# A change to a kernel

A Trainium2 kernel in Tile. Each change is traced through the code before it is run; then its result is given, and at the end why.

## The inputs

From the reference program:

~~~python
D_MODEL = 1024
BATCH = 1
SEQ = 1024
DEPTH = 1
DEC_BATCH = 8
DEC_SEQ = 8
PAST_LEN = 8192
PAGE_SIZE = 128
D_FF = 2816
POOL_WINDOWS = (2, 4, 8, 16)
N_POOL_GROUPS = 4
POOL_WIDTH = D_MODEL
POOL_GROUP = POOL_WIDTH // N_POOL_GROUPS
POOL_HIST = 16 - 1
SSD_EXPAND = 2
D_INNER = SSD_EXPAND * D_MODEL
SSD_HEAD_DIM = 64
N_SSD_HEADS = D_INNER // SSD_HEAD_DIM
N_SSD_GROUPS = 4
HEADS_PER_GROUP = N_SSD_HEADS // N_SSD_GROUPS
D_STATE = 128
CONV_WIDTH = 4
BC_DIM = N_SSD_GROUPS * D_STATE
CONV_DIM = D_INNER + 2 * BC_DIM
CHUNK = 128
N_BRANCHES = 2
IN_PROJ_DIM = POOL_WIDTH + D_INNER + CONV_DIM + N_SSD_HEADS + N_BRANCHES * D_MODEL
EPS = 1e-6
kernel_name = 'hybrid_pool_ssd_macaron_step'
~~~

The reference program's inputs, by name, type and shape:

~~~text
x_prompt: float32 [1, 1024, 1024]
x_sample: float32 [8, 8, 1024]
state_pool: float32 [1, 8, 15, 1024]
state_conv: float32 [1, 8, 3, 3072]
state_ssm: float32 [1, 8, 32, 64, 128]
norm_ffn1: float32 [1, 1024]
ffn1_w_in: float32 [1, 1024, 5632]
ffn1_w_out: float32 [1, 2816, 1024]
norm_mix: float32 [1, 1024]
w_in: float32 [1, 1024, 8224]
pool_w_group: float32 [1, 4, 256, 256]
pool_scale: float32 [1, 1024]
pool_w_out: float32 [1, 1024, 1024]
conv_w: float32 [1, 4, 3072]
conv_b: float32 [1, 3072]
dt_bias: float32 [1, 32]
a_log: float32 [1, 32]
d_skip: float32 [1, 32]
ssd_norm: float32 [1, 2048]
ssd_w_out: float32 [1, 2048, 1024]
w_o: float32 [1, 1024, 1024]
norm_ffn2: float32 [1, 1024]
ffn2_w_in: float32 [1, 1024, 5632]
ffn2_w_out: float32 [1, 2816, 1024]
norm_final: float32 [1024]
~~~

## The kernel

This version passes the check below. Parts that the changes do not touch are left out, as marked.

~~~python
from contextlib import ExitStack
import concourse.bass as bass
import concourse.tile as tile
from concourse import mybir
from concourse.masks import make_identity
from concourse._compat import with_exitstack
F32 = mybir.dt.float32
F32R = mybir.dt.float32r
I32 = mybir.dt.int32
AF = mybir.ActivationFunctionType
ALU = mybir.AluOpType
P = 128
D = 1024
KD = D // P
# ... lines 15 to 17 left out
NB, NT = 8, 8
NS = NB * NT
EPS = 1e-6
HIST = 15
CH = 128
NH, NG, HPG, HD, DS = 32, 4, 8, 64, 128
# ... lines 24 to 26 left out
HALVES = (0, 1)
NTOK = (512, 576)
PIECES = (((0, 512),), ((0, 288), (288, 576)), ((0, 256),), ((256, 576),))
HALF_OF = (0, 1, 1, 1)
NPAIR = (256, 288)
N_ACT, N_BIG, N_PD = 58, 3, 4
N_RAW, N_W = 6, 3
N_FX, N_S, N_PDF = 16, 4, 6
# ... lines 35 to 48 stand in the diff
F_Y = 0.5
X1_AT = 4.0
T_AT, T_PACE = (2.0, 2.0, 25.0, 2.0), 1.5
TURN_AT, CONST_AT = 60.0, 40.0
# ... lines 53 to 58 stand in the diff
    tc: tile.TileContext,
    x_prompt, x_sample, state_pool, state_conv, state_ssm,
    norm_ffn1, ffn1_w_in, ffn1_w_out, norm_mix, w_in, pool_w_group, pool_scale, pool_w_out,
    conv_w, conv_b, dt_bias, a_log, d_skip, ssd_norm, ssd_w_out, w_o,
    norm_ffn2, ffn2_w_in, ffn2_w_out, norm_final,
    c_tri, c_strict, c_tri_s, c_strict_s, c_bsel, c_invcnt,
    y_prompt, y_sample, new_pool_p, new_conv_p, new_ssm_p, new_pool_s, new_conv_s, new_ssm_s,
):
    nc = tc.nc
    V, S, T, G = nc.vector, nc.scalar, nc.tensor, nc.gpsimd
    dma = nc.sync.dma_start
    cp = ctx.enter_context(tc.tile_pool(name="const", bufs=1))
    sp = ctx.enter_context(tc.tile_pool(name="work", bufs=2))
    dp = ctx.enter_context(tc.tile_pool(name="dram", bufs=1, space=bass.MemoryType.DRAM))
    uid = [0]
    def nm(s):
        uid[0] += 1
        return f"{s}_{uid[0]}"
    def act(shape=(P, 576), dt=F32, name="a"):
        return sp.tile(list(shape), dt, tag="act", bufs=N_ACT, name=nm(name))
    stage = {}
    def open_stage(name, npd):
        st = ExitStack()
        stage["p"] = st.enter_context(tc.tile_pool(name=name, bufs=2))
        stage["ps"] = st.enter_context(tc.tile_pool(name=name + "_psum", bufs=8, space=bass.MemoryType.PSUM))
        stage["npd"], stage["name"] = npd, name
        return st
    def big(dt=F32, name="b"):
        return stage["p"].tile([P, 4, 576], dt, tag="big", bufs=N_BIG, name=nm(name))
    def small(shape, name="s", bufs=2, dt=F32, pool=None):
        return (pool or stage["p"]).tile(list(shape), dt, tag=name, bufs=bufs, name=nm(name))
    def fx(dt=F32, name="x"):
        if stage["name"] == "mix":
            return act((P, 576), dt, name)
        return stage["p"].tile([P, FXW], dt, tag="fx", bufs=N_FX, name=nm(name))
    def psum(tag="ps", name="ps"):
        npd = stage["npd"]
        return stage["ps"].tile([P, 512], F32, tag=tag, bufs=npd if tag == "pd" else 8 - npd, name=nm(name))
    pe = [0.0]
    chains = []
    class Chain:
        def __init__(self, gen, delay):
            self.gen, self.due, self.done = gen, pe[0] + delay, False
        def step(self):
            try:
                self.due = pe[0] + (next(self.gen) or 0.0)
            except StopIteration:
                self.done = True
                chains.remove(self)
    def start(gen, delay=0.0):
        c = Chain(gen, delay)
        chains.append(c)
        return c
# ... lines 112 to 120 left out
    def finish(c):
        while not c.done:
            c.step()
# ... lines 124 to 149 left out
    i_gm = row_vec(norm_mix[0], KD)
# ... lines 151 to 167 left out
        pt = psum("ps", "prow")
# ... lines 169 to 194 left out
        for hh in range(2):
# ... lines 196 to 202 left out
    xspill = [[dp.tile([P, NTOK[h]], F32, tag=f"xs{h}_{m}", name=f"xspill{h}_{m}") for m in range(KD)] for h in HALVES]
    accd = [[dp.tile([P, NTOK[h]], F32, tag=f"ac{h}_{m}", name=f"accd{h}_{m}") for m in range(KD)] for h in HALVES]
    TOK = ((0, 512), (512, 1088))
# ... lines 206 to 208 left out
    convd, zd, ddd, gd = (rows_of(a, b) for a, b in (("cv", 24), ("zd", 16), ("dd", KD), ("gd", 16)))
    dtd_ = rows_of("dtr", 1, p=NH)[0]
    acs_d = [dp.tile([4, NH, CH], F32, tag=f"acsd{h}", name=f"acsd{h}") for h in HALVES]
    acs_sd = dp.tile([NH, NS], F32, tag="acssd", name="acssd")
# ... lines 213 to 227 left out
        for ps_, (W, lo_) in enumerate(((Wh, False), (Wh, True), (Wl, False))):
# ... lines 229 to 235 left out
    def dense(w, rk0, nk, c0, xs, tag="pd", name="pd"):
        out = banks(xs, tag, name)
        for kb in range(0, nk, 4):
            n4 = min(4, nk - kb)
            wh, wl = load_w(w, rk0 + kb, n4, c0)
            for kk in range(n4):
                products(out, wh, wl, kk, slice(0, P), xs, kb + kk, nk)
                tick()
        return out
    def dense2(w, rk0, c0, xs, tags=("pd", "pd"), name="pd"):
        wh, wl = load_w(w, rk0, 2, c0, 2 * P)
        for j in range(2):
            out = banks(xs, tags[j], name)
            for k in range(2):
                products(out, wh, wl, k, slice(j * P, (j + 1) * P), xs, k, 2)
            yield out
            tick()
    def split(src, hi, lo, scale=1.0):
        S.activation(hi, src, AF.Identity, scale=scale)
        if isinstance(scale, float) and scale == 1.0:
            V.tensor_tensor(lo, src, hi.bitcast(F32), op=ALU.subtract)
        else:
            V.scalar_tensor_tensor(lo, src, scale, hi.bitcast(F32), op0=ALU.mult, op1=ALU.subtract)
    def newton(ss, fr):
        r, t = fr
        V.tensor_scalar(r.bitcast(I32), ss.bitcast(I32), -0.5, 1597463007.0, op0=ALU.mult, op1=ALU.add)
        V.tensor_scalar_mul(ss, ss, -0.5)
        for _ in range(3):
            V.tensor_tensor(t, r, r, op=ALU.mult)
            V.tensor_tensor(t, t, ss, op=ALU.mult)
            V.scalar_tensor_tensor(r, t, 1.5, r, op0=ALU.add, op1=ALU.mult)
    def squares(s, x):
        N = x.free_size()
        if not s:
            s.append(act((P, N), name="ssq"))
            S.activation(s[0], x, AF.Square)
        else:
# ... lines 273 to 279 stand in the diff
            sums = []
            for i, x in enumerate(tiles):
                squares(sums, x)
# ... lines 283 to 289 stand in the diff
            mm(pt[:n, c : c + 1], s[:, c * P : c * P + n], ones[:, 0:1])
        sm = small((P, 3, 5), "rsm", 2, pool=sp)
        v = sm[:, 2, :nch]
        if h == 1:
            G.memset(sm[:, 2, 4:5], 1.0)
        V.tensor_scalar(sm[:, 2, :4], pt[:, :4], 1.0 / count, EPS, op0=ALU.mult, op1=ALU.add)
# ... lines 296 to 302 stand in the diff
        tr(pt[:nch, :P], sm[:, 0, :nch], ident)
        rt = act((P, P), name="rt")
        S.copy(rt[:nch], pt[:nch, :P])
        dma(rd[:nch], rt[:nch])
        r = act((P, N), name="r")
        dma(r, rd.rearrange("c p -> (c p)")[:N].partition_broadcast(P))
        yield R_WAIT
        out.append(r)
        yield 1.5
    def func(out, pts, h, f, scale=1.0):
        for pt, (a, b) in zip(pts, PIECES[h]):
            S.activation(out[:, a:b], pt[:, : b - a], f, scale=scale)
    def wino_weights(w, ka, kb, nk, ca, cb, raws=None):
# ... lines 316 to 318 left out
        def add(a, b, op, name):
            t = stage["p"].tile([P, 4 * P], F32, tag="wsum", bufs=N_S, name=nm(name))[:, : nk * P]
            with tc.high_priority(hp[0]):
                G.tensor_tensor(t, a, b, op=op)
            return t
        def parts(a):
            wh, wl = (sp.tile([P, 4 * P], F32R, tag=t, bufs=N_W, name=nm(t))[:, : nk * P] for t in ("wh", "wl"))
            with tc.high_priority(hp[0]):
                S.activation(wh, a, AF.Copy)
                V.tensor_tensor(wl, a, wh.bitcast(F32), op=ALU.subtract)
            return wh.rearrange("p (k c) -> p k c", c=P), wl.rearrange("p (k c) -> p k c", c=P)
# ... lines 330 to 395 left out
    def ffn_in(wi, ff, xs):
        out = {}
        def after(p, i, bk):
            h = xs[i][0]
            n = NPAIR[h]
            A, B, C = (b[:, :n] if b is not None else None for b in bk)
            if p == "1":
                t = fx(name="t")
                out[i] = o = {"g": fx(name="g"), "t1": t[:, :n], "t5": t[:, :n], "t2": t[:, n : 2 * n]}
                S.copy(o["t1"], A)
                return
            o = out[i]
            g1, g2 = o["g"][:, :n], o["g"][:, n : 2 * n]
            if p == "2":
                V.tensor_tensor(g1, B, o["t1"], op=ALU.add)
                S.activation(g1, g1, AF.Silu)
            elif p == "6":
                S.copy(o["t2"], A)
            elif p == "5":
                S.copy(o["t5"], C)
            elif p == "7":
                V.tensor_tensor(o["t5"], A, o["t5"], op=ALU.add)
            elif p == "3":
                V.tensor_tensor(g2, C, o["t2"], op=ALU.add)
                S.activation(g2, g2, AF.Silu)
            else:
                V.tensor_tensor(g1, g1, A, op=ALU.mult)
                G.tensor_tensor(g2, g2, o["t5"], op=ALU.mult)
                dma(hdram[h][ff], o["g"][:, : 2 * n])
        wino(wino_weights(wi, 0, 4, 4, ff * P, FF + ff * P), 4, xs, after)
    def ffn_in_plain(wi, ff, x):
        h = x[0]
        g = fx(name="g")
        pg, pu = banks([x], "pd", "pg")[0], banks([x], "pd", "pu")[0]
# ... lines 430 to 436 left out
        for pt, (a, b) in zip(pu, PIECES[h]):
# ... lines 438 to 456 left out
    def ffn(wi, wo, prep, after, half=None, sums=None):
# ... lines 458 to 466 left out
        for h in HALVES:
            N = NTOK[h]
            parts = [], []
# ... lines 470 to 477 left out
            xt = []
            for ms in ((0, 1),) + tuple((m,) for m in range(2, KD)):
# ... lines 480 to 487 left out
                for m, pts in zip(ms, po):
                    x_ = fx(name="x")
# ... lines 490 to 508 left out
    def load_x(h, out):
        N = NTOK[h]
# ... lines 511 to 513 left out
        for src, _, c in blocks:
# ... lines 515 to 524 left out
        for i, (_, c0, c) in enumerate(blocks):
# ... lines 526 to 536 left out
        for i, (_, c0, c) in enumerate(blocks):
# ... lines 538 to 542 left out
        hi, lo, xn = [None] * KD, [None] * KD, [None] * KD
        for k in range(KD):
# ... lines 545 to 547 left out
            x = fx(name="xn") if k >= 4 else act((P, 576), name="xn")
            a, b = act((P, 576), F32R, "hi"), act((P, 576), F32R, "lo")
            g = cols[:, i_g1 + k : i_g1 + k + 1]
            S.activation(x[:, :512], pt, AF.Copy, scale=g)
            V.tensor_scalar_mul(a[:, :512], pt, g)
            if h == 1:
                ps_ = pq[:, k * NS : (k + 1) * NS]
                S.activation(x[:, 512:N], ps_, AF.Copy, scale=g)
                V.tensor_scalar_mul(a[:, 512:N], ps_, g)
            (G if k % 2 else V).tensor_tensor(b[:, :N], x[:, :N], a[:, :N].bitcast(F32), op=ALU.subtract)
            hi[k], lo[k], xn[k] = a, b, x
            yield 0.9
        out.append((h, hi, lo, xn))
    def turn_x(h):
        for q in range(2):
            x = [fx(name="xr") for _ in range(4)]
            for src, c0, c in blocks_of(h):
                t = fx(name="xin2")
                dma(t[:c, :512], src[:, q * 512 : (q + 1) * 512])
                yield 4.0
                pt = psum("ps", "ptr")
                for k in range(4):
                    tr(pt[:, k * P : k * P + c], t[:c, k * P : (k + 1) * P], ident[:c, :c])
                for k in range(4):
                    (V.tensor_copy if k % 2 else S.copy)(x[k][:, c0 : c0 + c], pt[:, k * P : k * P + c])
# ... lines 573 to 588 stand in the diff
            if keep == "dram":
                dma(xnd[k], x[:, :N])
            hi.append(a)
            lo.append(b)
            xn.append(x)
            yield pace
        out.append((h, hi, lo, xn))
    wi1 = ffn1_w_in[0]
# ... lines 597 to 603 stand in the diff
    prep1[0][0].step()
    for kb in (0, 4):
        for c0 in (0, FF):
            ahead[kb, c0] = load_w(wi1, kb, 4, c0)
    prep1[1][0].step()
    def turn():
        for h in HALVES:
            yield from turn_x(h)
# ... lines 612 to 614 left out
    ffn(wi1, ffn1_w_out[0], prep1, after1, sums=sums1)
    W = w_in[0]
    def proj_pair(ca, cb, off, done, halves=HALVES, weights=None):
        xs = [(h, XM[h]) for h in halves]
        tiles = {}
        def after(p, i, bk):
            h = xs[i][0]
            n = NPAIR[h]
            A, B, C = (b[:, :n] if b is not None else None for b in bk)
            if p == "1":
                tiles[i] = fx(name="ra"), fx(name="rb")
            ra, rb = tiles[i]
            f, l = slice(off, off + n), slice(off + n, off + 2 * n)
            if p == "1":
                S.copy(rb[:, l], A)
            elif p == "2":
                V.tensor_tensor(ra[:, f], B, rb[:, l], op=ALU.add)
            elif p == "6":
                S.copy(rb[:, f], A)
            elif p == "5":
                S.copy(rb[:, l], C)
            elif p == "7":
                V.tensor_tensor(rb[:, l], A, rb[:, l], op=ALU.add)
            elif p == "3":
                V.tensor_tensor(ra[:, l], C, rb[:, f], op=ALU.add)
            else:
                S.copy(rb[:, f], A)
                done(h, ra, rb)
        wino(wino_weights(W, 0, 4, 4, ca, cb), 4, xs, after)
    def plain_in(x):
        h, N = x[0], NTOK[x[0]]
        pd = dense(W, 0, KD, OFF_DT, [x], name="pdt")[0]
        d = fx(name="dfm")[:NH]
        for pt, (a, b) in zip(pd, PIECES[h]):
# ... lines 649 to 663 left out
    def gate_pair(j, halves=HALVES):
        proj_pair(OFF_G0 + j * P, OFF_G0 + (j + 1) * P, 0, whole(AF.Tanh, 0.5, gd[j], gd[j + 1]), halves)
    def conv_pair(a, b, hist, st, i):
        raw0 = {}
        def conv(h, ct, raw, i):
# ... lines 669 to 680 left out
            parts = [(t[:, :512], lambda j: raw[:, j : j + 512])]
            if h == 1:
                parts.append((t[:, 512:N].rearrange("p (b t) -> p b t", t=NT), lambda j: raws[:, :, j : j + NT]))
            for o, f in parts:
                S.activation(o, f(0), AF.Identity, bias=cols[:, i_cb + ct : i_cb + ct + 1],
                             scale=cols[:, i_cw[0] + ct : i_cw[0] + ct + 1])
# ... lines 687 to 730 left out
    def u_pair(k0, sin, ost):
        w = 2 << (k0 // 2)
        raw0 = {}
        def mean(h, k, raw):
# ... lines 735 to 753 left out
            cur, curs = raw, raws
            sh = 1
            while sh < w:
# ... lines 757 to 764 left out
                cur = nx
                sh *= 2
                yield C_PACE
            dd = fx(name="dd")
            V.scalar_tensor_tensor(dd[:, :512], cur[:, HIST : HIST + 512], 1.0 / w, raw[:, HIST : HIST + 512],
                                   op0=ALU.mult, op1=ALU.subtract)
            if h == 0:
                V.tensor_tensor(dd[:, : w - 1], cur[:, HIST : HIST + w - 1], invcnt[:, : w - 1], op=ALU.mult)
                V.tensor_tensor(dd[:, : w - 1], dd[:, : w - 1], raw[:, HIST : HIST + w - 1], op=ALU.subtract)
            else:
                V.scalar_tensor_tensor(dd[:, 512:N].rearrange("p (b t) -> p b t", t=NT), curs[:, :, HIST:], 1.0 / w,
                                       raws[:, :, HIST:], op0=ALU.mult, op1=ALU.subtract)
            dma(ddd[k][:, slice(*TOK[h])], dd[:, :N])
        def done(h, ra, rb):
            def both():
                yield from mean(h, k0, ra)
                yield from mean(h, k0 + 1, rb)
            ends.append(start(both()))
        proj_pair(OFF_U + k0 * P, OFF_U + (k0 + 1) * P, HIST, done)
    def pool_in():
# ... lines 785 to 789 left out
            sin.append(t)
        return sin, [fx(name="ost")[:79] for _ in range(2)]
    def pool_out_rows(ost):
        for q in range(2):
            cs = slice(q * 512, (q + 1) * 512)
            dma(new_pool_p[0, 0, :, cs], ost[q][:HIST, :512])
# ... lines 796 to 801 stand in the diff
        dma(t[:, : NTOK[0]], xnd[k])
        xn0.append(t)
    finish(prepm[0][0])
    prepm[0][1][0] = prepm[0][1][0][:3] + (xn0,)
    XM = operands(prepm, plain_in, M_AT)
    ends = []
    def settle():
        for c in ends:
            finish(c)
# ... lines 811 to 813 left out
    for k in range(0, KD, 2):
        u_pair(k, sin, ost)
        if zs:
            z_pair(zs.pop(0))
    settle()
    pool_out_rows(ost)
    for g in range(NG):
        hist, st_, c = conv_in(g)
        finish(c)
        conv_pair(16 + g, 20 + g, hist, st_, 0)
        if zs:
            z_pair(zs.pop(0))
        conv_pair(4 * g, 4 * g + 1, hist, st_, 2)
        conv_pair(4 * g + 2, 4 * g + 3, hist, st_, 4)
        gate_pair(4 * g)
        settle()
# ... lines 830 to 837 stand in the diff
    wg = pool_w_group[0]
    def reload(h):
        t = []
        for m in range(KD):
            x_ = act((P, NTOK[h]), name="xr")
            dma(x_, xspill[h][m])
            t.append(x_)
        return t
    def mix_dt(h, out):
        N = NTOK[h]
# ... lines 848 to 850 left out
        dma(dfm, dtd_[:, slice(*TOK[h])])
        def chain():
            yield 3
            pt = psum("ps", "pdtT")
            x_ = act((P, 160), name="dtx")
            if h == 1:
                G.memset(x_[:, 128:160], 0.0)
            for c in range(4):
                tr(pt[:, c * NH : (c + 1) * NH], dfm[:, c * P : (c + 1) * P], ident[:NH, :NH])
            if h == 1:
                tr(pt[:NS, 128:160], dfm[:, 512:576], ident[:NH, :NH])
            V.tensor_copy(x_[:, :128], pt[:, :128])
            if h == 1:
                V.tensor_copy(x_[:NS, 128:160], pt[:NS, 128:160])
            e, s, q, dA = (act((P, 160), name="dt" + c)[:, :n] for c in "esqA")
            dt = small((P, 160), "dt", 2)[:, :n]
            xx = x_[:, :n]
            S.activation(e, xx, AF.Abs)
            S.activation(e, e, AF.Exp, scale=-1.0)
# ... lines 870 to 874 left out
            for d in (13, 11, 9, 7, 5, 3):
                V.scalar_tensor_tensor(e, e, 1.0 / d, q, op0=ALU.add, op1=ALU.mult)
            V.scalar_tensor_tensor(e, e, 1.0, s, op0=ALU.add, op1=ALU.mult)
            V.tensor_scalar_max(q, xx, 0.0)
            V.scalar_tensor_tensor(dt, e, 2.0, q, op0=ALU.mult, op1=ALU.add)
            V.tensor_tensor(dA.rearrange("p (c h) -> p c h", h=NH), dt.rearrange("p (c h) -> p c h", h=NH),
                            Abc.unsqueeze(1).broadcast_to([P, nch, NH]), op=ALU.mult)
            yield 6
            acs = small((P, 160), "acs", 2)[:, :n]
            dtd = small((P, 160), "dtd", 2)[:, :n]
            cd = small((P, 128), "cd", 2)
            pa = psum("ps", "pacs")
            mm(pa[:, 0:128], tri, dA[:, :128])
            mm(pa[:, 128:256], strict, dA[:, :128])
# ... lines 889 to 895 stand in the diff
            dma(acs_d[h].rearrange("c h l -> (c h) l"), afm)
            V.tensor_tensor(dtd[:, :128], dtd[:, :128], dt[:, :128], op=ALU.mult)
            cdp = dtd3 = None
            if h == 1:
                ps_ = psum("ps", "pacss")
                ds_ = dA[:NS, 128:160]
                mm(ps_[:NS, 0:32], tri_s, ds_)
# ... lines 903 to 909 stand in the diff
                V.tensor_copy(sfm[:, 0:64], ps_[:NH, 64:128])
                S.activation(sfm[:, 64:72], ps_[:NH, 128:136], AF.Exp)
                dma(acs_sd, sfm[:, 0:64])
                dma(cd_sd, sfm[:, 64:72])
                dma(dtd_sd, dtd[:NS, 128:160])
                dtd3 = small((96, 2, NH), "dtd3", 1)
                for i in range(3):
                    dma(dtd3[i * 32 : (i + 1) * 32], dtd_sd.rearrange("(b t) h -> t b h", b=2))
                cdp = small((P, 16, NB), "cdp", 1)
                csrc = cd_sd.rearrange("(q h) b -> h q b", h=2)
                for hh in range(2):
                    dma(cdp[hh * HD : (hh + 1) * HD], csrc[hh].partition_broadcast(HD))
            out.extend([dt, acs, dtd, cd, (cdp, dtd3)])
        return start(chain())
# ... lines 924 to 956 stand in the diff
        xs4 = big(name="xs4")
        dma(Bf, convd[16 + g][:, hs])
        dma(Cf, convd[20 + g][:, hs])
        for j in range(4):
            dma(xs4[:, j, :N], convd[4 * g + j][:, hs])
        return Bf, Cf, xs4
    def sample_parts(g, Bf, xs4, dtd3):
        out = []
        for i in range(2):
            tok = slice(512 + 32 * i, 544 + 32 * i)
            xr = act((P, 5, 96), name="xr")
            S.copy(xr[:, :4, :].rearrange("p j (r t) -> p j r t", r=3), xs4[:, :, tok].unsqueeze(2).broadcast_to([P, 4, 3, 32]))
            S.copy(xr[:, 4, :].rearrange("p (r t) -> p r t", r=3), Bf[:, tok].unsqueeze(1).broadcast_to([P, 3, 32]))
            px, pb = psum("ps", "px3"), psum("ps", "pb3")
            for j in range(4):
                tr(px[:96, j * P : (j + 1) * P], xr[:, j, :], ident)
            tr(pb[:96, :P], xr[:, 4, :], ident)
            xd, X3 = act((P, 512), name="xd3")[:96], act((P, 512), F32R, "X3")[:96]
            V.tensor_tensor(xd.rearrange("p (h d) -> p h d", d=HD), px[:96, :].rearrange("p (h d) -> p h d", d=HD),
                            dtd3[:, i, g * HPG : (g + 1) * HPG].unsqueeze(2).broadcast_to([96, HPG, HD]), op=ALU.mult)
            S.activation(X3, xd, AF.Copy)
            V.tensor_tensor(X3[32:64], xd[32:64], X3[32:64].bitcast(F32), op=ALU.subtract)
            B3 = small((96, P), "B3", 1, F32R)
            S.activation(B3, pb[:96, :P], AF.Copy)
            V.tensor_tensor(B3[64:96], pb[64:96, :P], B3[64:96].bitcast(F32), op=ALU.subtract)
            bb = act((P, 4, P), F32R, "bblk")[:96]
            V.tensor_tensor(bb, B3.bitcast(F32).unsqueeze(1).broadcast_to([96, 4, P]),
                            bsel3.unsqueeze(2).broadcast_to([96, 4, P]), op=ALU.mult)
# ... lines 985 to 1008 stand in the diff
            tr(px[:L, j * P : (j + 1) * P], xs4[:, j, tok], ident)
        pb = psum("ps", "pcb")
        mm(pb[:L, 0:L], Bf[:, tok], Cf[:, tok])
        if not smp:
            tr(pb[:L, 128:256], Bf[:, tok], ident)
        cbm = small((P, P), "cbm", 2)
        V.tensor_tensor(cbm[:L, :L], pb[:L, :L], tri_s if smp else tri, op=ALU.mult)
        btok = None
        if not smp:
            btok = small((P, P), "btok", 2)
            S.copy(btok, pb[:, 128:256])
        xp = act((P, 512), name="xp")
        V.tensor_tensor(xp[:L, :].rearrange("p (h d) -> p h d", d=HD), px[:L, :].rearrange("p (h d) -> p h d", d=HD),
                        dt[:L, hcs].unsqueeze(2).broadcast_to([L, HPG, HD]), op=ALU.mult)
        if smp:
            xd = sample_parts(g, Bf, xs4, cdp[1])
        else:
            xd = act((P, 512), name="xd")
# ... lines 1027 to 1046 stand in the diff
        ysl = y4[:, :, tok]
        first = h == 0 and c == 0
        if smp:
            po = psum("ps", "pyos")
            units = [(pr, bh) for pr in range(4) for bh in range(2)]
            def src(u):
                gp = g * 4 + u[0]
                return state_ssm[0, u[1] * 4 : u[1] * 4 + 4, 2 * gp : 2 * gp + 2].rearrange("b h p n -> (h p) b n")
            def load(u):
                t = act((P, 4, P), name="h0")
                dma(t, src(u))
                return t
            def turn(h0):
                pt = psum("ps", "ph0T")
                for b in range(4):
                    tr(pt[:, b * P : (b + 1) * P], h0[:, b, :], ident)
                hT = act((P, 4, P), name="h0T")
                S.copy(hT.rearrange("p b n -> p (b n)"), pt)
                return hT
            h0s = {0: load(units[0]), 1: load(units[1])}
            yield STEP_S
            hTs = {0: turn(h0s[0])}
            for i, (pr, bh) in enumerate(units):
                if i + 2 < len(units):
                    h0s[i + 2] = load(units[i + 2])
                yield STEP_S
                if i + 1 < len(units):
                    hTs[i + 1] = turn(h0s[i + 1])
                hT, h0 = hTs.pop(i), h0s.pop(i)
                gp = g * 4 + pr
                for b in range(4):
                    bb = bh * 4 + b
                    mm(po[:, pr * L + bb * NT : pr * L + (bb + 1) * NT], hT[:, b, :],
# ... lines 1080 to 1088 stand in the diff
            po = psum("ps", "pyo")
            for pr in range(4):
# ... lines 1091 to 1097 stand in the diff
            V.tensor_tensor(ysl, ysl, pyv, op=ALU.add)
        else:
            V.tensor_tensor(ea, po[:, : 4 * L].rearrange("p (q l) -> p q l", l=L), ea, op=ALU.mult)
            V.tensor_tensor(ea, ea, pyv, op=ALU.add)
            G.tensor_tensor(ysl, ysl, ea, op=ALU.add)
    def ssd_st(h, g, c, a, dts):
        cd = dts[3]
        btok, xd = a[4], a[2]
        hc = c * NH + g * HPG
# ... lines 1107 to 1109 left out
        pst = psum("ps", "pst")
        mm(pst, btok, xd)
        hn_ = act((P, 512), name="hst")
        with tc.high_priority(HP_ST):
            if hold is None:
                S.copy(hn_, pst)
            else:
                G.tensor_tensor(hn_.rearrange("p (h d) -> p h d", d=HD), hold.rearrange("p (h d) -> p h d", d=HD),
                                cd[:, hc : hc + HPG].unsqueeze(2).broadcast_to([P, HPG, HD]), op=ALU.mult)
                V.tensor_tensor(hn_, hn_, pst, op=ALU.add)
        hstate[g] = hn_
        return hold
    def ssd_group(h, g, Bf, Cf, xs4, y4, dts):
        N = NTOK[h]
        for j in range(4):
            S.activation(y4[:, j, :N], xs4[:, j, :N], AF.Copy, scale=Dcol[:, g * 4 + j : g * 4 + j + 1])
        yield SSD0[h]
        prev = None
        step = STEP[h]
        for c in range(4 + h):
            ga = ssd_a(h, g, c, Bf, Cf, xs4, dts)
            next(ga)
            yield step
            try:
                next(ga)
            except StopIteration as e:
                a = e.value
            yield step
            if prev:
                for w in ssd_b(h, g, *prev, Cf, y4, dts):
                    yield w
            prev = (c, a, ssd_st(h, g, c, a, dts))
        yield step
        for w in ssd_b(h, g, *prev, Cf, y4, dts):
            yield w
        if h == 1:
            pt = psum("ps", "pfin")
            for j in range(4):
                tr(pt[:, j * P : (j + 1) * P], hstate[g][:, j * P : (j + 1) * P], ident)
            fo = act((P, 512), name="fin")
            S.copy(fo, pt)
            dma(new_ssm_p[0, 0, g * HPG : (g + 1) * HPG].rearrange("(q h) p n -> (h p) q n", h=2),
                fo.rearrange("p (q n) -> p q n", n=P))
    def gating(h, g, y4, z4, out):
# ... lines 1154 to 1164 stand in the diff
            V.tensor_tensor(y4[:, j, :N], y4[:, j, :N], rr[0], op=ALU.mult)
            split(y4[:, j, :N], a, b, cols[:, i_sn + g * 4 + j : i_sn + g * 4 + j + 1])
            yh.append(a)
            yl.append(b)
            yield GP[1]
        out.append((h, yh, yl))
    dts, pend, used = ([], []), {}, [0]
    def until(ready):
        while not ready():
            min(chains, key=lambda q: q.due).step()
    def scan():
        units = [(h, g) for h in HALVES for g in range(NG)]
# ... lines 1177 to 1269 stand in the diff
    finish(c)
    prep2.append(((lambda o: (start(norm_parts(x1, 1, i_g2, o, 0.5, "tiles", sums2), 0.5), o)))([]))
    nfb = []
    prompt = [(h, y_prompt[0, (4 * h + i) * P : (4 * h + i + 1) * P, :], i * P, P) for h in HALVES for i in range(4)]
    sample = (1, y_sample.rearrange("b t d -> (b t) d"), 512, NS)
    parts = (prompt[:4], prompt[4:] + [sample])
    def turn_out(g, q, i, tag="ps"):
        h, _, c0, n = parts[g][i]
        pt = psum(tag, "ptf")
# ... lines 1279 to 1284 left out
    def final_head(g):
        if not nfb:
            for q in range(2):
                nfb.append(act((P, 512), name="nfb"))
                dma(nfb[q], norm_final[q * 512 : (q + 1) * 512].partition_broadcast(P))
        fss.append(small((P, 4, 6), "fss", 2, pool=sp))
        if g == 1:
            G.memset(fss[g], 1.0)
        yield 1.0
        for i in range(len(parts[g])):
# ... lines 1295 to 1308 left out
        for i, (_, dst, c0, n) in enumerate(parts[g]):
# ... lines 1310 to 1363 left out
    for i, (shape, dtype) in enumerate(_OUTS):
# ... lines 1365 to 1370 left out
~~~

## The check

Each version is built for the chip and then run in the instruction-level simulator with its race detector on. The run must end, and the outputs must be finite and agree with the reference within bounds. A version can fail by a data race, a semaphore race, a deadlock, NaN or inf, wrong values, a read of memory that it has not written, or a refusal by the build. The simulator fills memory that was never written with NaN and refuses most reads of bytes that still belong to an earlier tile. Tile gives a tile its slot at its first write; tiles of one tag take their slots in the order in which the code first writes them, while other ready work may be reordered; a deadlock over slots is found when the kernel is built.

## Change 1, to the kernel above

~~~diff
--- before.py
+++ after.py
@@ -35,14 +35,14 @@
 N_PLAIN, N_APART, N_ZP = 3, 1, 4
 FXW = 592
 PRODUCTS = (("1", 0), ("2", 1), ("6", 0), ("5", 2), ("7", 0), ("3", 2), ("4", 0))
-STEP = (6.5, 4.8)
+STEP = (5.2, 3.0)
 SSD0 = (2.0, 2.0)
 C_PACE = 1.0
 M_AT = (0.5, 1.0)
 STEP_S = 2.5
 GP = (0.7, 1.2)
 PACE = 2.0
-HN_PACE = 0.5
+HN_PACE = (1.5, 1.2)
 MP = 2.0
 R_WAIT0 = 3.0
 R_WAIT = 5.0
@@ -53,6 +53,7 @@
 HP, HP_ST = 40, 0
 N_PRE = 3
 AHEAD = 2
+G_WAIT = (7.0, 5.0)
 @with_exitstack
 def tile_hybrid_pool_ssd_macaron(
     ctx: ExitStack,
@@ -273,7 +274,8 @@
             q = act((P, N), name="sq")
             S.activation(q, x, AF.Square)
             V.tensor_tensor(s[0], s[0], q, op=ALU.add)
-    def rstd(tiles, h, count, out, pace=1.0, sums=None):
+    def rstd(tiles, h, count, out, pace=1.0, sums=None, waits=None):
+        w0, w1 = waits or (max(pace, 1.5), R_WAIT0)
         N = NTOK[h]
         nch = 4 + h
         if sums is None:
@@ -283,7 +285,7 @@
                 if i % 2:
                     yield pace
         s = sums[0]
-        yield max(pace, 1.5)
+        yield w0
         pt = psum("ps", "pss")
         for c in range(nch):
             n = P if c < 4 else NS
@@ -296,7 +298,7 @@
         if h == 1:
             V.tensor_scalar(sm[:NS, 2, 4:5], pt[:NS, 4:5], 1.0 / count, EPS, op0=ALU.mult, op1=ALU.add)
         newton(v, (sm[:, 0, :nch], sm[:, 1, :nch]))
-        yield R_WAIT0
+        yield w1
         rd = dp.tile([5, P], F32, tag=f"rd{rd_n[0] % 4}", name=nm("rd"))
         rd_n[0] += 1
         pt = psum("ps", "prt")
@@ -573,16 +575,16 @@
                 yield 2.0
             for k in range(4):
                 dma(xspill[h][q * 4 + k], x[k][:, : NTOK[h]])
-    def norm_parts(xt, h, gi, out, pace=1.0, keep="tiles", sums=None):
+    def norm_parts(xt, h, gi, out, pace=1.0, keep="tiles", sums=None, waits=None):
         N = NTOK[h]
         rr = []
-        yield from rstd([t[:, :N] for t in xt], h, D, rr, pace, sums)
+        yield from rstd([t[:, :N] for t in xt], h, D, rr, pace, sums, waits)
         hi, lo, xn = [], [], []
         for k in range(KD):
             if keep == "tiles":
                 x = fx(name="xn") if k >= 4 else act((P, 576), name="xn")
             else:
-                x = xt[k] if keep == "place" else act((P, 576), name="xn")
+                x = xt[k]
             a, b = act((P, 576), F32R, "hi"), act((P, 576), F32R, "lo")
             V.scalar_tensor_tensor(x[:, :N], xt[k][:, :N], cols[:, gi + k : gi + k + 1], rr[0], op0=ALU.mult, op1=ALU.mult)
             split(x[:, :N], a[:, :N], b[:, :N])
@@ -597,7 +599,8 @@
     sums1, prepm = ([], []), []
     def after1(h, xt):
         o = []
-        prepm.append((start(norm_parts(xt, h, i_gm, o, HN_PACE, "place" if h else "dram", sums1[h])), o))
+        prepm.append((start(norm_parts(xt, h, i_gm, o, HN_PACE[h], "place" if h else "dram", sums1[h],
+                                         None if h else (4.0, 4.0))), o))
     st = open_stage("ffn1", N_PDF)
     finish(start(load_cols(0, nr0)))
     prep1 = [(start(load_x(h, o)), o) for h, o in ((0, []), (1, []))]
@@ -796,6 +799,16 @@
             for b in range(NB):
                 dma(new_pool_s[0, b, 7:HIST, cs], ost[q][HIST + b * NT : HIST + (b + 1) * NT, :512])
         dma(new_pool_s[0, :, 0:7, :], state_pool[0, :, 8:HIST, :])
+    dparts = {}
+    def pool_parts(h, k, only=False):
+        if (h, k) not in dparts:
+            N = NTOK[h]
+            dd = act((P, N), name="dd")
+            dma(dd, ddd[k][:, slice(*TOK[h])])
+            a, b = act((P, N), F32R, "dh"), act((P, N), F32R, "dl")
+            split(dd, a, b)
+            dparts[h, k] = a, b
+        return None if only else dparts.pop((h, k))
     xn0 = []
     for k in range(KD):
         t = act((P, 576), name="xn")
@@ -830,8 +843,10 @@
         conv_out(g, st_)
     for j in (2, 6, 10):
         gate_pair(j)
-    for h in HALVES:
-        gate_pair(14, (h,))
+    gate_pair(14, (0,))
+    for k in range(4):
+        pool_parts(0, k, True)
+    gate_pair(14, (1,))
     st.close()
     st = open_stage("mix", N_PD)
     hstate = [None] * NG
@@ -889,7 +904,7 @@
             mm(pa[:, 256:384], ones, dA[:, :128])
             mm(pa[:, 384:512], dA[:, :128], tri)
             afm = act((P, P), name="afm")
-            V.tensor_copy(acs[:, :128], pa[:, 0:128])
+            V.tensor_scalar_mul(acs[:, :128], pa[:, 0:128], -1.0)
             S.activation(dtd[:, :128], pa[:, 128:256], AF.Exp)
             S.activation(cd, pa[:, 256:384], AF.Exp)
             V.tensor_copy(afm, pa[:, 384:512])
@@ -903,7 +918,7 @@
                 mm(ps_[:NS, 32:64], strict_s, ds_)
                 mm(ps_[:NH, 64:128], ds_, tri_s)
                 mm(ps_[:NH, 128:136], ds_, bsel)
-                V.tensor_copy(acs[:NS, 128:160], ps_[:NS, 0:32])
+                V.tensor_scalar_mul(acs[:NS, 128:160], ps_[:NS, 0:32], -1.0)
                 S.activation(dtd[:NS, 128:160], ps_[:NS, 32:64], AF.Exp)
                 V.tensor_tensor(dtd[:NS, 128:160], dtd[:NS, 128:160], dt[:NS, 128:160], op=ALU.mult)
                 sfm = act((NH, 128), name="sfm")
@@ -924,33 +939,27 @@
     def mix_pool(h):
         N, hs = NTOK[h], slice(*TOK[h])
         fh, fl = [None] * KD, [None] * KD
-        dh, dl = [None] * KD, [None] * KD
-        def parts(k):
-            dd = act((P, N), name="dd")
-            dma(dd, ddd[k][:, hs])
-            dh[k], dl[k] = act((P, N), F32R, "dh"), act((P, N), F32R, "dl")
-            split(dd, dh[k], dl[k])
         def group(gi):
-            sl = slice(gi * 2, gi * 2 + 2)
-            for j, pg in enumerate(dense2(wg[gi], 0, 0, [(h, dh[sl], dl[sl])], ("ps", "ps"), name="pgm")):
+            dh, dl = zip(pool_parts(h, 2 * gi), pool_parts(h, 2 * gi + 1))
+            for j, pg in enumerate(dense2(wg[gi], 0, 0, [(h, dh, dl)], ("ps", "ps"), name="pgm")):
                 m = gi * 2 + j
                 fh[m], fl[m] = act((P, N), F32R, "fh"), act((P, N), F32R, "fl")
                 for pt, (a, b) in zip(pg[0], PIECES[h]):
                     split(pt[:, : b - a], fh[m][:, a:b], fl[m][:, a:b], cols[:, i_ps + m : i_ps + m + 1])
-        for k in range(4):
-            parts(k)
+        def out(ms):
+            for m in ms:
+                t0 = act((P, N), name="t0")
+                dma(t0, gd[m][:, hs])
+                pb = dense(pool_w_out[0], 0, KD, m * P, [(h, fh, fl)], name="pbp")[0]
+                for pt, (a, b) in zip(pb, PIECES[h]):
+                    V.scalar_tensor_tensor(t0[:, a:b], t0[:, a:b], 1.0, pt[:, : b - a], op0=ALU.add, op1=ALU.mult)
+                dma(accd[h][m], t0)
         for gi in range(4):
+            if gi < 3:
+                for k in (2 * gi + 2, 2 * gi + 3):
+                    pool_parts(h, k, True)
             group(gi)
-            if gi < 2:
-                parts(2 * gi + 4)
-                parts(2 * gi + 5)
-        for m in range(KD):
-            t0 = act((P, N), name="t0")
-            dma(t0, gd[m][:, hs])
-            pb = dense(pool_w_out[0], 0, KD, m * P, [(h, fh, fl)], name="pbp")[0]
-            for pt, (a, b) in zip(pb, PIECES[h]):
-                V.scalar_tensor_tensor(t0[:, a:b], t0[:, a:b], 1.0, pt[:, : b - a], op0=ALU.add, op1=ALU.mult)
-            dma(accd[h][m], t0)
+        return out
     def load_group(h, g):
         N, hs = NTOK[h], slice(*TOK[h])
         Bf, Cf = act((P, N), name="Bf"), act((P, N), name="Cf")
@@ -985,24 +994,18 @@
             out.append((X3, bb))
         return out
     def ssd_a(h, g, c, Bf, Cf, xs4, dts):
-        dt, acs, dtd, cd, cdp = dts
+        dt, nacs, dtd, cd, cdp = dts
         smp = c == 4
         L = NS if smp else CH
         t0 = 512 if smp else c * CH
         tok = slice(t0, t0 + L)
         hc = c * NH + g * HPG
         hcs = slice(hc, hc + HPG)
-        nq = 1 if smp else 2
-        hq = HPG // nq
-        abs_ = []
-        for q in range(nq):
-            ab = act((P, hq, L), name="ab")
-            if smp:
-                dma(ab, acs_sd[g * HPG : (g + 1) * HPG].partition_broadcast(P))
-            else:
-                r0 = g * HPG + q * hq
-                dma(ab, acs_d[h][c, r0 : r0 + hq].partition_broadcast(P))
-            abs_.append(ab)
+        ab = stage["p"].tile([P, HPG, P], F32, tag="ab", bufs=2, name=nm("ab"))[:, :, :L]
+        if smp:
+            dma(ab, acs_sd[g * HPG : (g + 1) * HPG].partition_broadcast(P))
+        else:
+            dma(ab, acs_d[h][c, g * HPG : (g + 1) * HPG].partition_broadcast(P))
         yield
         px = psum("ps", "pxT")
         for j in range(4):
@@ -1027,20 +1030,17 @@
             V.tensor_tensor(xd[:L, :].rearrange("p (h d) -> p h d", d=HD), px[:L, :].rearrange("p (h d) -> p h d", d=HD),
                             dtd[:L, hcs].unsqueeze(2).broadcast_to([L, HPG, HD]), op=ALU.mult)
         ea = act((P, 4, L), name="ea")
-        for q, ab in enumerate(abs_):
-            av = ab.rearrange("p (q h) l -> p q h l", h=2)
-            ev = ea[:, q * (hq // 2) : (q + 1) * (hq // 2), :]
-            for hh in range(2):
-                S.activation(ev[hh * HD : (hh + 1) * HD], av[hh * HD : (hh + 1) * HD, :, hh, :], AF.Exp)
-            for i in range(hq):
-                V.tensor_scalar(ab[:L, i, :], ab[:L, i, :], acs[:L, hc + q * hq + i : hc + q * hq + i + 1], 0.0,
-                                op0=ALU.subtract, op1=ALU.min)
-            S.activation(ab[:L], ab[:L], AF.Exp)
-            V.tensor_tensor(ab[:L], ab[:L], cbm[:L, :L].unsqueeze(1).broadcast_to([L, hq, L]), op=ALU.mult)
-        return abs_, xp, xd, ea, btok, L, tok
+        av = ab.rearrange("p (q h) l -> p q h l", h=2)
+        for hh in range(2):
+            S.activation(ea[hh * HD : (hh + 1) * HD], av[hh * HD : (hh + 1) * HD, :, hh, :], AF.Exp)
+        for i in range(HPG):
+            S.activation(ab[:L, i, :], ab[:L, i, :], AF.Exp, bias=nacs[:L, hc + i : hc + i + 1])
+        V.scalar_tensor_tensor(ab[:L], ab[:L], 1.0, cbm[:L, :L].unsqueeze(1).broadcast_to([L, HPG, L]),
+                               op0=ALU.min, op1=ALU.mult)
+        return ab, xp, xd, ea, btok, L, tok
     def ssd_b(h, g, c, a, hold, Cf, y4, dts):
-        dt, acs, dtd, cd, cdp = dts
-        abs_, xp, xd, ea, btok, L, tok = a
+        dt, nacs, dtd, cd, cdp = dts
+        ab, xp, xd, ea, btok, L, tok = a
         smp = c == 4
         hc = c * NH + g * HPG
         hcs = slice(hc, hc + HPG)
@@ -1080,9 +1080,8 @@
                        Cf[:, 512 + bb * NT : 512 + (bb + 1) * NT])
                 pn = psum("ps", "pnew")
                 mm(pn, xd[bh][0][:, pr * P : (pr + 1) * P], xd[bh][1].rearrange("p b n -> p (b n)"))
-                for b in range(4):
-                    V.scalar_tensor_tensor(h0[:, b, :], h0[:, b, :], cdp[0][:, gp, bh * 4 + b : bh * 4 + b + 1],
-                                           pn[:, b * P : (b + 1) * P], op0=ALU.mult, op1=ALU.add)
+                G.tensor_tensor(h0, h0, cdp[0][:, gp, bh * 4 : bh * 4 + 4].unsqueeze(2).broadcast_to([P, 4, P]), op=ALU.mult)
+                V.tensor_tensor(h0.rearrange("p b n -> p (b n)"), h0.rearrange("p b n -> p (b n)"), pn, op=ALU.add)
                 dst = new_ssm_s[0, bh * 4 : bh * 4 + 4, 2 * gp : 2 * gp + 2].rearrange("b h p n -> (h p) b n")
                 dma(dst, h0)
         elif not first:
@@ -1091,7 +1090,7 @@
                 mm(po[:, pr * L : (pr + 1) * L], hold[:, pr * P : (pr + 1) * P], Cf[:, tok])
         py = psum("ps", "pyd")
         for i in range(HPG):
-            m_ = abs_[i // abs_[0].shape[1]][:L, i % abs_[0].shape[1], :]
+            m_ = ab[:L, i, :]
             mm(py[(i % 2) * HD : (i % 2 + 1) * HD, (i // 2) * L : (i // 2 + 1) * L], xp[:L, i * HD : (i + 1) * HD], m_)
         pyv = py[:, : 4 * L].rearrange("p (q l) -> p q l", l=L)
         if first:
@@ -1154,11 +1153,14 @@
         N = NTOK[h]
         sums = []
         for j in range(4):
+            if j + 2 < 4:
+                z4.append(act((P, N), name="z"))
+                dma(z4[-1], zd[g * 4 + j + 2][:, slice(*TOK[h])])
             G.tensor_tensor(y4[:, j, :N], z4[j], y4[:, j, :N], op=ALU.mult)
             squares(sums, y4[:, j, :N])
             yield GP[0]
         rr = []
-        yield from rstd(None, h, 512, rr, GP[0], sums)
+        yield from rstd(None, h, 512, rr, GP[0], sums, G_WAIT)
         yh, yl = [], []
         for j in range(4):
             a, b = act((P, N), F32R, "yh"), act((P, N), F32R, "yl")
@@ -1177,93 +1179,95 @@
         nxt = load_group(*units[0])
         for u, (h, g) in enumerate(units):
             N, hs = NTOK[h], slice(*TOK[h])
-            cur = nxt
+            cur, nxt = nxt, None
             while u - used[0] > AHEAD:
                 yield 1.0
             while not dts[h]:
                 yield 1.0
             y4 = big(name="y4")
-            body = ssd_group(h, g, *cur, y4, dts[h])
-            yield next(body)
-            if u + 1 < len(units):
-                nxt = load_group(*units[u + 1])
             z4 = []
-            for w in body:
-                if len(z4) < 4:
-                    j = len(z4)
+            for n, w in enumerate(ssd_group(h, g, *cur, y4, dts[h])):
+                yield w
+                if n == 4 and u + 1 < len(units):
+                    nxt = load_group(*units[u + 1])
+                if n >= 5 and len(z4) < 2:
                     z4.append(act((P, N), name="z"))
-                    dma(z4[j], zd[g * 4 + j][:, hs])
-                yield w
+                    dma(z4[-1], zd[g * 4 + len(z4) - 1][:, hs])
             yn = []
             pend[h, g] = (start(gating(h, g, y4, z4, yn)), yn)
+    acc2 = [[None] * KD for _ in HALVES]
+    def ssd_out(h, g, after=None):
+        until(lambda: (h, g) in pend)
+        finish(pend[h, g][0])
+        used[0] += 1
+        y = pend.pop((h, g))[1][0]
+        for m in range(KD):
+            pb = dense(ssd_w_out[0], g * 4, 4, m * P, [y], name="pso")[0]
+            if g == 0:
+                acc2[h][m] = act((P, NTOK[h]), name="acc2")
+            for pt, (a, b) in zip(pb, PIECES[h]):
+                if g == 0:
+                    S.copy(acc2[h][m][:, a:b], pt[:, : b - a])
+                else:
+                    V.tensor_tensor(acc2[h][m][:, a:b], acc2[h][m][:, a:b], pt[:, : b - a], op=ALU.add)
+            if after:
+                after(m)
     def mix_out(h, prep_next, sums):
         N, hs = NTOK[h], slice(*TOK[h])
-        acc2 = [None] * KD
-        t1 = [None] * KD
-        def yn(g):
-            until(lambda: (h, g) in pend)
-            finish(pend[h, g][0])
-            used[0] += 1
-            return pend.pop((h, g))[1][0]
-        for g in range(NG - 1):
-            y = yn(g)
-            for m in range(KD):
-                pb = dense(ssd_w_out[0], g * 4, 4, m * P, [y], name="pso")[0]
-                if g == 0:
-                    acc2[m] = act((P, N), name="acc2")
-                for pt, (a, b) in zip(pb, PIECES[h]):
-                    if g == 0:
-                        S.copy(acc2[m][:, a:b], pt[:, : b - a])
-                    else:
-                        V.tensor_tensor(acc2[m][:, a:b], acc2[m][:, a:b], pt[:, : b - a], op=ALU.add)
-        def merge_head():
-            for m in range(KD):
-                t1[m] = act((P, N), name="t1")
-                dma(t1[m], gd[KD + m][:, hs])
-                ac = act((P, N), name="ac")
-                dma(ac, accd[h][m])
-                yield MP
-                V.scalar_tensor_tensor(acc2[m], t1[m], 1.0, acc2[m], op0=ALU.add, op1=ALU.mult)
-                G.tensor_tensor(acc2[m], acc2[m], ac, op=ALU.add)
-                merged[0] += 1
-        mh, ml, merged = [], [], [0]
-        ch = start(merge_head())
-        y = yn(NG - 1)
+        mh, ml, gs = [], [], []
+        def load(m):
+            t, ac = act((P, N), name="t1"), act((P, N), name="ac")
+            dma(t, gd[KD + m][:, hs])
+            dma(ac, accd[h][m])
+            gs.append((t, ac))
+        def merge(m):
+            if m + 2 < KD:
+                load(m + 2)
+            t, ac = gs[m]
+            x = acc2[h][m]
+            V.scalar_tensor_tensor(x, t, 1.0, x, op0=ALU.add, op1=ALU.mult)
+            G.tensor_tensor(x, x, ac, op=ALU.add)
+            a, b = act((P, N), F32R, "mh"), act((P, N), F32R, "ml")
+            split(x, a, b, 0.5)
+            mh.append(a)
+            ml.append(b)
+        load(0)
+        load(1)
+        ssd_out(h, NG - 1, merge)
+        nxt = prep_next()
+        out = [act((P, N), name="x2") for _ in range(2)]
+        for m in range(2):
+            dma(out[m], xspill[h][m])
         for m in range(KD):
-            pb = dense(ssd_w_out[0], (NG - 1) * 4, 4, m * P, [y], name="pso")[0]
-            while merged[0] <= m:
-                ch.step()
-            a_, b_ = act((P, N), F32R, "mh"), act((P, N), F32R, "ml")
-            for pt, (a, b) in zip(pb, PIECES[h]):
-                V.scalar_tensor_tensor(t1[m][:, a:b], t1[m][:, a:b], 1.0, pt[:, : b - a], op0=ALU.add, op1=ALU.mult)
-            V.tensor_tensor(t1[m], t1[m], acc2[m], op=ALU.add)
-            split(t1[m], a_, b_, 0.5)
-            mh.append(a_)
-            ml.append(b_)
-        nxt = prep_next()
-        out = []
-        for m in range(KD):
+            if m + 2 < KD:
+                out.append(act((P, N), name="x2"))
+                dma(out[-1], xspill[h][m + 2])
             pw = dense(w_o[0], 0, KD, m * P, [(h, mh, ml)], name="pwo")[0]
-            x_ = act((P, N), name="x2")
-            dma(x_, xspill[h][m])
+            x_ = out[m]
             for pt, (a, b) in zip(pw, PIECES[h]):
                 V.tensor_tensor(x_[:, a:b], x_[:, a:b], pt[:, : b - a], op=ALU.add)
             dma(xspill[h][m], x_)
             if h:
                 squares(sums, x_)
-            out.append(x_)
         return nxt, out
     prep2, sums2 = [], []
     def prep_a2():
         o = []
         prep2.append((start(norm_parts(reload(0), 0, i_g2, o, PACE)), o))
         return prep2[0][0]
-    cdt = mix_dt(0, dts[0])
+    mix_dt(0, dts[0])
     start(scan())
-    mix_pool(0)
+    mix_pool(0)(range(KD))
+    ssd_out(0, 0)
     mix_dt(1, dts[1])
-    mix_pool(1)
+    pool1 = mix_pool(1)
+    pool1(range(3))
+    ssd_out(0, 1)
+    pool1(range(3, KD))
+    ssd_out(0, 2)
     mix_out(0, lambda: None, None)
+    for g in range(NG - 1):
+        ssd_out(1, g)
     c, x1 = mix_out(1, prep_a2, sums2)
     st.close()
     st = open_stage("ffn2", N_PDF)
~~~

### Trace

1. Hunks in order.
- Constants: STEP shrinks, HN_PACE becomes a pair, G_WAIT is new.
- rstd and norm_parts: new `waits`; keep "dram" now normalises in place in `xt[k]`.
- after1: the paces are indexed by h.
- pool_parts and dparts: tag act, eight tiles prefetched between the two halves of gate_pair(14).
- mix_dt: tile acs holds the negated sums.
- mix_pool: returns `out`.
- ssd_a: one tile of new tag ab, bufs=2; the subtract and clamp before Exp become a bias and a min after it.
- ssd_b sample: h0 is scaled on GpSimd, then added to PSUM on VectorE.
- gating and scan: z tiles are loaded later, load_group at n == 4.
- ssd_out and mix_out: accumulation, merge and x2 loads are reordered.

2. In-place normalisation for h=0. Does anything need the old `xt[k]`, and does `xnd[k]` exist before it is read? The multiply reads `xt[k]` and writes the same address; `split` and `dma(xnd[k], x[:, :N])` follow. Tile orders the earlier spill read against this write. h=1 already runs this branch with "place". The reload `dma(t[:, : NTOK[0]], xnd[k])` stands before `finish(prepm[0][0])`, so the chain must have emitted all eight stores by then. Its waits are 4 + 4 + 5 + 1.5 + 8×1.5 = 26.5 units. Between lie the output products of half 1: D_FF/128 = 22 k-tiles for each of 8 columns, 176 ticks. The tick body is left out, but the chain would have to lag far behind for a read to come first. Likely closed.

3. fx slots under the slower pace. Eight h=0 x tiles may still be live while half 1 writes eight more: 16 = N_FX for the x tiles alone. The norm itself asks for no fx tile, and it now asks for eight fewer act tiles. No cycle is visible.

4. pool_parts. h=0: k = 0..3 are made early; `ddd[k]` was written in u_pair and `settle()` ran. In mix_pool, gi=0 finds 2, 3 present; gi=1 makes 4, 5; gi=2 makes 6, 7; gi=3 makes none. `zip(pool_parts(h, 2 * gi), pool_parts(h, 2 * gi + 1))` gives (a0, a1) and (b0, b1), so dh, dl are pairs for `dense2`, nk = 2. h=1: gi=0 makes 2, 3 and group(0) makes 0, 1 on demand. Every pair exists before use and is popped once. The early tiles are of pool sp, so `st.close()` does not take them.

5. ab slots. Loop: ab(c) is first written in the first `next(ga)`, while ab(c-1) waits for ssd_b(c-1) later in that trip. ab(c+1) comes in the next trip, after the code of ssd_b(c-1). Two live, two slots. The last trip (c=3, or 4 for h=1) ends with ssd_b before the next group. Sample: L=64, the slice is [P, 8, 64] and `acs_sd[...].partition_broadcast(P)` gives the same.

6. Space. Mix-stage pool: big 3×9216 = 27648; dt, acs, dtd 3×1280; cd 1024; dtd3 256; cdp 512; cbm 1024; btok 1024; B3 512, together 8192; ab 2×4096 = 8192. Sum 44032. The ffn1 stage, with the same const and sp beside it, holds fx 16×2368 = 37888 and wsum 4×2048 = 8192, 46080. Mix stays below what already fits, as far as printed tags go.

7. The new exponent. `bias=nacs[:L, hc + i : hc + i + 1]` gives exp(acs[l] − acs[s]). The sums fall with l, since A is taken as negative, so for l < s the argument is positive and Exp may reach +inf if decays are strong. Does inf survive? `op0=ALU.min` with 1.0 makes it 1, then cbm, zero there by `tri`, gives 0. The min stands before the mult, so no inf×0. The Trainium skill states that an ACTIVATE computes func(scale·in + bias) with a per-partition bias operand, so the sign is right. In-place order: `ea` reads ab before the loop overwrites it, tracked by Tile.

8. Other readers of acs. afm still copies `pa[:, 384:512]` unnegated, so acs_d keeps its sign; sample acs_sd comes from sfm, also unnegated. ssd_b unpacks nacs and does not use it in the lines shown. Both writers of the tile negate, `[:, :128]` and `[:NS, 128:160]`. Closed.

9. Sample state. `G.tensor_tensor(h0, h0, cdp[0][...]...)`: all SBUF, legal for GpSimd, which the Trainium skill bars only from PSUM. The PSUM operand pn goes to VectorE, one PSUM input. turn(h0s[i]) was emitted before, so hT holds the old state, and dma follows the add.

10. z4 and n. Yields for a prompt group: n=0; 1, 2; 3, 4; 5, 6; 7, 8; 9. load_group at n=4 always happens. z[0], z[1] come at n = 5, 6; gating appends z[2] at j=0 and z[3] at j=1. At j, z4[j] exists. Big slots: xs4(u), y4(u), xs4(u+1) and perhaps y4(u-1) make four for three. The extra load waits for gating(u-1), which needs no big tile of a later order, so it drains.

11. Chain loops. Can `until` spin, since pe stands still there while the chains it steps issue no PE work? scan yields 1.0 for ever only while `u - used[0] > AHEAD` or dts[h] is empty. When (h, g) of unit v is sought, used = v, so the first test does not hold for that unit. mix_dt(1) starts before mix_pool(1) and the pool and ssd_out ticks; its 9 units of waits pass before unit 4. pend is set when gating starts, and `finish` drives gating directly. Closed.

12. act slots, 58. During ssd_out(0, 1): fh, fl 16, acc2 8, y 8, B/C 4, hstate 5, two chunks 6, z 2, about 49. mix_out(1): mh, ml 16, x2 8, xn, hi, lo 24, sums and r about 3, about 51, with scan over. The worst case where scan runs three groups ahead is 24 + 2 + 4 + 8 + 16 plus t0, about 56, but step paces make scan trail. Tight, yet y is freed by products that ask for no act tile.

13. merge. load(0), load(1), then load(m+2) before merge(m); acc2[h][m] has had all four groups by then. The arithmetic (1+t)·acc2 + ac, halved in split, equals the earlier sum. accd[1][0..7] are all stored by pool1 before mix_out(1). x2 loads precede the store of the same xspill[m].

14. Forecast. No certain fault. The riskiest new access is the unclamped Exp, closed by `op0=ALU.min` ahead of the mask; next come act pressure and the xnd reload, both with margin. The version is expected to pass.

Verdict before the run: it passes the check (chance of passing: 80 in 100).

### Result

The version produced NaN or inf.

~~~text
NonfiniteError: dt.float32@ab_2810_18152_set+640:[[1024, 128], [1, 128]]_acted has 180 nonfinite elements, 1.0986328125%
~~~

## Trying a fix

The message names tile `ab`, rows of 1024 elements, 128 partitions, 128 columns from offset 640. 640 = 5×128, so this is head i = 5 of a prompt chunk; 180 of 16384 elements are the printed 1.0986328125%. The writer is `S.activation(ab[:L, i, :], ab[:L, i, :], AF.Exp, bias=nacs[...])`. Row s holds acs[l] − acs[s]; above the diagonal, l < s, that is positive and Exp overflows. Step 7 reckoned with this inf and trusted the later `op0=ALU.min`, but the check refuses the activation's own output. The change set it off by dropping the subtract and clamp ahead of Exp. A repair must bound the argument before Exp. Flooring −acs[l] at nacs[s] in one pass keeps the bias form and the negated tile. No other printed Exp lost a clamp.

~~~diff
--- before.py
+++ after.py
@@ -1034,6 +1034,8 @@
         for hh in range(2):
             S.activation(ea[hh * HD : (hh + 1) * HD], av[hh * HD : (hh + 1) * HD, :, hh, :], AF.Exp)
+        V.scalar_tensor_tensor(ab[:L], ab[:L], -1.0, nacs[:L, hcs].unsqueeze(2).broadcast_to([L, HPG, L]),
+                               op0=ALU.mult, op1=ALU.max)
         for i in range(HPG):
-            S.activation(ab[:L, i, :], ab[:L, i, :], AF.Exp, bias=nacs[:L, hc + i : hc + i + 1])
+            S.activation(ab[:L, i, :], ab[:L, i, :], AF.Exp, bias=nacs[:L, hc + i : hc + i + 1], scale=-1.0)
         V.scalar_tensor_tensor(ab[:L], ab[:L], 1.0, cbm[:L, :L].unsqueeze(1).broadcast_to([L, HPG, L]),
                                op0=ALU.min, op1=ALU.mult)
~~~

The tile becomes max(−acs[l], −acs[s]); Exp with scale −1.0 and bias −acs[s] then sees min(acs[l], acs[s]) − acs[s], never above zero, so no inf arises. Entries on and below the diagonal keep their value. The pass runs in place after both `ea` reads and needs no tile. Sample columns 128 to 159 hold the same negation. The remaining risk is a race or value fault later in the run, hidden until now. Chance of passing: 85 in 100.

The patched version passed the check.

The run confirms that the bounded argument ends the nonfinite values and that no second fault was hidden; the patched version was not run on a chip. It cures the fault that the check reports. It adds one VectorE instruction to each call of `ssd_a`, and the remaining `op0=ALU.min` is now redundant. The try says "Above the diagonal, l < s" and that entries "on and below the diagonal keep their value"; with s the partition and l the column, l < s lies below it, and the entries kept are those on and above.

## Why change 1 failed

The check lists NaN or inf as a failure, and the message names an on-chip tile, which is not an output of the kernel, so here the activation's own output counts.

Before the change, `op0=ALU.subtract, op1=ALU.min` with 0.0 stood ahead of Exp and kept the masked half of the block at or below 1.

On a chip the following `op0=ALU.min` with 1.0 precedes the mult, and cbm is 0 there, so by arithmetic +inf would become 0: only the checker objects. Not run on a chip.

The trace in hindsight. Step 7 went wrong. It saw that "Exp may reach +inf if decays are strong", then asked "Does inf survive?" and closed on `op0=ALU.min`. That tests the final product. The step assumed without checking that a value repaired later is not judged, although the check lists NaN or inf as a failure without exempting intermediate tiles.

The printed code showed it: the removed lines took the minimum with 0.0 before Exp, and the new lines took it after. Whether the decays exceed the overflow point needed the inputs, but the removed clamp marked the risk.

Step 14 repeated the error by naming this access the riskiest and calling it closed. The sums of steps 2 and 6 recount correctly: 26.5 units, and 44032 and 46080 bytes. Step 12 is wrong to say that "y is freed by products that ask for no act tile": in `ssd_out` the loop over the products asks for acc2 tiles at g == 0, and at the last group `merge` asks for t1, ac, mh and ml tiles before the last use of y. The act pressure of step 12 and the `xnd` reload of step 2 stand unchanged in the patched version, which passed.

To carry over. When a change moves a clamp from before an Exp to after it, check the Exp's own output on the masked half too: under a check that inspects intermediate results, a later min does not undo an overflow already written.
